# A change to a kernel

A Trainium2 kernel in raw Bass. Each change is traced through the code before it is run; then its result is given, and at the end why.

## The inputs

From the reference program:

~~~python
D_MODEL = 1024
BATCH = 1
SEQ = 1024
DEPTH = 2
DEC_BATCH = 1
DEC_SEQ = 256
PAST_LEN = 128
N_MIXERS = 2
N_CONV_LAYERS = (DEPTH + 1) // 2
N_ATTN_LAYERS = DEPTH // 2
CONV_WIDTH = 31
N_HEADS = 16
HEAD_DIM = D_MODEL // N_HEADS
N_KV_HEADS = 4
GROUP = N_HEADS // N_KV_HEADS
WINDOW = 128
BLOCK = 128
D_FF = 2752
FFN_CONV_WIDTH = 3
LN_EPS = 1e-5
NEG_BIG = -1e30
DEEPNORM_ALPHA = (2.0 * DEPTH) ** 0.25
DEEPNORM_BETA = (8.0 * DEPTH) ** -0.25
kernel_name = "hybrid_conformer_swa_convffn_encoder"
_drawn_inputs = setup_inputs
def setup_inputs(seed: int = 0) -> dict:
    key = jax.random.key(seed)
    ks = jax.random.split(key, 32)
    D, F, KVD = D_MODEL, D_FF, N_KV_HEADS * HEAD_DIM
    nA, nB = N_CONV_LAYERS, N_ATTN_LAYERS
    def nrm(k, shape, scale):
        return jax.random.normal(k, shape, jnp.float32) * scale
    def gain(k, shape):
        return 1.0 + nrm(k, shape, 0.02)
    beta = DEEPNORM_BETA
    w_k = nrm(ks[10], (nB, D, KVD), D ** -0.5)
    w_v = nrm(ks[11], (nB, D, KVD), D ** -0.5 * beta)
    return {
        "x_prompt": nrm(ks[0], (BATCH, SEQ, D), 1.0),
        "x_sample": nrm(ks[1], (DEC_BATCH, DEC_SEQ, D), 1.0),
        "conv_w_pw1": nrm(ks[2], (nA, D, 2 * D), D ** -0.5),
        "conv_b_pw1": nrm(ks[3], (nA, 2 * D), 0.02),
        "conv_w_dw": nrm(ks[4], (nA, CONV_WIDTH, D), CONV_WIDTH ** -0.5),
        "conv_b_dw": nrm(ks[5], (nA, D), 0.02),
        "conv_norm_g": gain(ks[6], (nA, D)),
        "conv_norm_b": nrm(ks[7], (nA, D), 0.02),
        "conv_w_pw2": nrm(ks[8], (nA, D, D), D ** -0.5 * beta),
        "conv_b_pw2": nrm(ks[9], (nA, D), 0.02),
        "attn_w_q": nrm(ks[12], (nB, D, N_HEADS * HEAD_DIM), D ** -0.5),
        "attn_w_kv": jnp.concatenate([w_k, w_v], axis=-1),
        "attn_w_o": nrm(ks[13], (nB, N_HEADS * HEAD_DIM, D), D ** -0.5 * beta),
        "attn_sink": nrm(ks[14], (nB, N_HEADS), 0.5),
        "ffn_w_up": nrm(ks[15], (DEPTH, D, 2 * F), D ** -0.5),
        "ffn_w_dw": nrm(ks[16], (DEPTH, FFN_CONV_WIDTH, 2 * F), FFN_CONV_WIDTH ** -0.5),
        "ffn_b_dw": nrm(ks[17], (DEPTH, 2 * F), 0.02),
        "ffn_w_down": nrm(ks[18], (DEPTH, F, D), F ** -0.5 * beta),
        "ln_mix_g": gain(ks[19], (DEPTH, D)),
        "ln_mix_b": nrm(ks[20], (DEPTH, D), 0.02),
        "ln_ffn_g": gain(ks[21], (DEPTH, D)),
        "ln_ffn_b": nrm(ks[22], (DEPTH, D), 0.02),
    }
def setup_inputs(seed=0):
    import zlib
    import numpy as np
    out = dict(_drawn_inputs(seed))
    spreads = {}
    factors = {'conv_b_pw1': 8.0,
     'conv_b_dw': 6.591,
     'conv_norm_g': 22.647,
     'conv_norm_b': 24.206,
     'conv_b_pw2': 21.607,
     'attn_sink': 8.0,
     'ffn_b_dw': 6.666}
    for name, (base, spread) in spreads.items():
        noise = np.random.default_rng([zlib.crc32(name.encode()), seed]).standard_normal(out[name].shape)
        drawn = base * np.exp(spread * noise) if base else spread * noise
        out[name] = __import__('jax').numpy.asarray(drawn.astype(out[name].dtype))
    for name, factor in factors.items():
        out[name] = (out[name] * factor).astype(out[name].dtype)
    return out
~~~

## The kernel

This version passes the check below. Parts that the changes do not touch are left out, as marked.

~~~python
from contextlib import ExitStack
import concourse.bass as bass
from concourse import mybir
F32 = mybir.dt.float32
F32R = mybir.dt.float32r
I32 = mybir.dt.int32
ALU = mybir.AluOpType
ACT = mybir.ActivationFunctionType
AX_X = mybir.AxisListType.X
P = 128
HALF = 512
RAW = 4
RING = 8
class Count:
# ... lines 15 to 23 left out
    def rounds(self, engine, count, body, per_round):
        body(0, True)
        before = self.n
# ... lines 27 to 31 left out
def trunk(nc, w, out_prompt, out_sample, residual_dram):
    D = w["x_prompt"].shape[2]
    S0, S1 = w["x_prompt"].shape[1], w["x_sample"].shape[1]
    T = S0 + S1
    TT = T // P
    KT = D // P
    T0 = S0 // P
# ... lines 39 to 56 left out
    CHUNKS = [(0, HALF), (HALF, HALF), (S0, S1)]
    assert S0 == 2 * HALF and S1 <= HALF and FR == 64 and D == 2 * HALF and HD == 64
# ... lines 59 to 63 left out
    assert 2 * PAIRS_F + 1 == FT and FT % 2 == 1
    H_STEPS = FT + 1
    H_RING = 4
    UNIT = 2
    B_PW1 = 0
# ... lines 69 to 75 stand in the diff
    N_FFN = N_UP + N_DOWN_PIECES
    RAWS_UP = 4 * FT + 2
# ... lines 78 to 85 left out
    FFN_BASE = [B_FFN0, B_FFN1]
    RAW_BASE = [B_FFN0, B_FFN1 - FEWER]
    N_RAWS = N_PIECES - 2 * FEWER
    with ExitStack() as ctx:
        def sb(name, shape, dt=F32, where=ctx):
            return where.enter_context(nc.sbuf_tensor(name, shape, dt))
# ... lines 92 to 105 left out
        with ExitStack() as a:
            gain_end = sb("gain_rows_end", [P, D], where=a)
            shift_end = sb("shift_rows_end", [P, D], where=a)
# ... lines 109 to 148 left out
        mv = sb("mean_var", [P, TT, 2])
# ... lines 150 to 207 left out
        turned = sem("tile_turned")
        turned_hi = sem("turned_hi")
        turned_lo = sem("turned_lo")
# ... lines 211 to 227 left out
        std_ready = sem("std_ready")
        conv_var = sem("conv_variances_ready")
        conv_std = sem("conv_deviations_ready")
        var_ready = sem("var_ready")
        gains_landed = sem("gains_landed")
        bias_landed = sem("bias_landed")
        ln_ready = sem("ln_ready")
        out_gained = sem("out_gained")
        inverse_ready = sem("inverse_ready")
        out_normed = sem("out_normed")
        out_ready = sem("out_ready")
# ... lines 239 to 273 left out
        down_kept = sem("ffn_down_kept")
# ... lines 275 to 300 left out
        DOWN = []
        for phase, name in enumerate(PHASES):
            m_all = range(PAIRS_F)
            h_of = {"p2": [("h", 2 * m + 1, 0) for m in m_all], "p1": [("h", 2 * m, 0) for m in m_all],
                    "p4": [("h", 2 * m + 1, HALF) for m in m_all], "p5": [("s", m, 0) for m in m_all],
                    "p6": [("s", m, 1) for m in m_all], "p7": [("s", m, 2) for m in m_all],
                    "p3": [("s", m, 3) for m in m_all], "e22": []}[name]
            w_of = {"p2": [("w", 2 * m + 1, 0) for m in m_all], "p1": [("w", 2 * m, 0) for m in m_all],
                    "p3": [("w", 2 * m + 1, 1) for m in m_all], "p5": [("t", m, 0) for m in m_all],
                    "p6": [("t", m, 1) for m in m_all], "p7": [("t", m, 2) for m in m_all],
                    "p4": [("t", m, 3) for m in m_all], "e22": []}[name]
            if name in ("p2", "p4", "e22", "p3"):
                t0, n = {"p2": (0, 0), "p4": (HALF, 0), "e22": (HALF, 1), "p3": (0, 1)}[name]
                h_of += [("h", f, t0) for f in (FT - 1, FT)]
                w_of += [("w", f, n) for f in (FT - 1, FT)]
# ... lines 316 to 332 stand in the diff
            return min(N_DOWN_PIECES, first_piece(i - 3) + 8) if i >= 4 else (3, 5, 6, 8)[i]
        def pieces_of(i):
            return range(pieces_by(i - 1) if i else 0, pieces_by(i))
# ... lines 336 to 357 left out
        for layer in range(DEPTH):
# ... lines 359 to 437 left out
        def _(sp):
# ... lines 439 to 488 left out
            def ffn_pieces(layer):
# ... lines 490 to 512 left out
                for i in range(H_ALL):
# ... lines 514 to 519 left out
                    if i >= H_RING:
                        sp.wait_ge(h_low, H_ALL * layer + i - H_RING + 1)
# ... lines 522 to 527 left out
                        sp.wait_ge(s_stored[v], 16 * PAIRS_F * (layer + 1))
                        source = s_dram[f, v]
# ... lines 530 to 537 stand in the diff
            def down_weight_sums(layer, f):
                down, done, t0 = w["ffn_w_down"][layer], 16 * PAIRS_F * layer, 4 * PAIRS_F * layer
# ... lines 540 to 555 left out
                else:
                    sp.wait_ge(tsum_ready, t0 + 4 * m + 3)
                    sp.dma_start(t_dram[m, 0], wst[0][:]).then_inc(w_stored[0], 16)
                    sp.dma_start(t_dram[m, 2], wst[1][:]).then_inc(w_stored[1], 16)
# ... lines 560 to 568 stand in the diff
                column_piece(raw_of(B_KV + j), w["attn_w_kv"][0], KVD, j, n=2, width=KVD)
            for j in range(4):
# ... lines 571 to 577 left out
            for n in range(2):
                for k in range(KT):
                    r = raw_of(B_O + n * KT + k)
                    slot_free(r)
                    for s in range(2):
                        sp.dma_start(raw[s * HD:(s + 1) * HD, r % RAW, :],
# ... lines 584 to 591 stand in the diff
        HALVES = (slice(0, HD), slice(HD, P))
        MOVED_FROM = (HALVES[1], HALVES[0])
        ROW = S0 + PAD + S1
        EARLY = 4
# ... lines 596 to 605 left out
        TILES_TO = [(c0 + n) // P for c0, n in CHUNKS]
        def last_diag(j):
            where = slice(None), j // TILES_TO[0], cols(j % TILES_TO[0])
# ... lines 609 to 611 left out
        assert (LAST_PAIRS - 1) // TILES_TO[0] < LAST_ROW
        last_glu = [part[:].rearrange("p k t -> p (k t)")[:, LAST_ROW * XW:LAST_ROW * XW + WIDE] for part in (XH, XL)]
        N_PROJ = 2 * TT
# ... lines 615 to 621 stand in the diff
            out = []
            for item in text.split(","):
                what, j = item.split()
                out.append((what, tuple(int(v) for v in j.split(".")) if "." in j else int(j)))
# ... lines 626 to 630 left out
        TAIL_ORDER_V = steps("add 0, add 1, add 2, stats 8, add 3, norm 8, stats 9, low 8, norm 9, low 9")
        @block.gpsimd
        def _(pool):
            step = Count()
            pool.memset(ident[:], 0.0).then_inc(pool_step, step.one())
            pool.wait_ge(pool_step, step.now())
            pool.affine_select(out=ident[:], in_=ident[:], compare_op=ALU.not_equal, fill=1.0, base=0,
                               pattern=[[-1, P]], channel_multiplier=1).then_inc(consts_ready, 1)
            pool.memset(eps[:, 0:1], EPS).then_inc(pool_step, step.one())
# ... lines 640 to 647 left out
            def split_low(p, hi_value):
                pool.wait_ge(piece_hi, hi_value)
                pool.tensor_tensor(WL[:, ring(p), :], raw[:, raw_of(p) % RAW, :], WH[:, ring(p), :].bitcast(F32),
                                   ALU.subtract).then_inc(piece_split, 1)
            pool.iota(dist_i[:], pattern=[[-1, 3 * P]], base=P, channel_multiplier=1).then_inc(pool_step, step.one())
            pool.wait_ge(pool_step, step.now())
            pool.tensor_copy(dist[:], dist_i[:]).then_inc(pool_step, step.one())
            pool.wait_ge(pool_step, step.now())
            pool.affine_select(out=dist[:], in_=dist[:], compare_op=ALU.is_ge, fill=FAR, base=0,
                               pattern=[[1, 3 * P]], channel_multiplier=-1).then_inc(pool_step, step.one())
            pool.wait_ge(pool_step, step.now())
# ... lines 659 to 675 left out
            def normalise_part(i, half):
                pool.wait_ge(recip_ready, 2 * i + half + 1)
                for s in range(by_vector(i, half).stop, (half + 1) * HALF_HEADS):
                    part = probs_of(i)[:, s, score_columns(ATT[i][0])]
                    ins = pool.tensor_scalar(part, part, srec[:, i % 4, s:s + 1], None, ALU.mult)
                ins.then_inc(probs_ready_pool, 1)
            def low(p, source):
                pool.wait_ge(piece_hi, p + 1)
                pool.tensor_tensor(WL[:, ring(p), :], source, WH[:, ring(p), :].bitcast(F32), ALU.subtract
# ... lines 685 to 687 left out
            def first_row_sum(layer, j):
                pool.wait_ge(res_stored[j], 16 * (RES_FFN + 2 * layer))
                pool.wait_ge(cell_turned, CELLS * layer + 2 * j + 2)
# ... lines 691 to 697 stand in the diff
                pool.wait_ge(halves_summed, 4 * layer + j + 1)
                pool.tensor_tensor(a11, a21, a11, ALU.subtract).then_inc(s2_ready, 1)
            def row_sum_3(layer, j):
                pool.wait_ge(cell_turned, CELLS * layer + 8 + j + 1)
                pool.wait_ge(s2_ready, 4 * layer + j + 1)
                pool.tensor_tensor(y[:, j, 0:HALF], y[:, j + 4, HALF:D], y[:, j, 0:HALF], ALU.subtract
                                   ).then_inc(s3_ready, 1)
            def row_sum_4(layer, j):
                pool.wait_ge(s1_ready, 4 * layer + j + 1)
                pool.wait_ge(halves_summed, 4 * layer + j + 1)
                pool.tensor_tensor(y[:, j, HALF:D], y[:, j, HALF:D], y[:, j + 4, 0:HALF], ALU.subtract
# ... lines 709 to 711 left out
            def s3(layer, m):
# ... lines 713 to 719 left out
                pool.tensor_tensor(s3_rows[:], a11, a21, ALU.subtract).then_inc(hsum_ready, 1)
            def s1(layer, m):
# ... lines 722 to 725 left out
                pool.tensor_tensor(a21, a21, a22, ALU.add).then_inc(hsum_ready, 1)
            def s2(layer, m):
                a11, a12, a21, a22 = h_halves(m)
                pool.wait_ge(hsum_ready, 4 * (PAIRS_F * layer + m) + 2)
                pool.tensor_tensor(a11, a21, a11, ALU.subtract).then_inc(hsum_ready, 1)
            def s4(layer, m):
# ... lines 732 to 734 left out
                pool.tensor_tensor(a12, a12, a11, ALU.subtract).then_inc(hsum_ready, 1)
            def t1(layer, m):
# ... lines 737 to 740 left out
                pool.tensor_tensor(b11, b12, b11, ALU.subtract).then_inc(tsum_ready, 1)
            def t3(layer, m):
# ... lines 743 to 746 left out
                pool.tensor_tensor(b12, b22, b12, ALU.subtract).then_inc(tsum_ready, 1)
            def t2(layer, m):
# ... lines 749 to 751 left out
                pool.tensor_tensor(b22, b22, b11, ALU.subtract).then_inc(tsum_ready, 1)
            def t4(layer, m):
# ... lines 754 to 757 left out
                pool.tensor_tensor(b21, b21, t2_rows, ALU.subtract).then_inc(tsum_ready, 1)
            def ffn(layer):
# ... lines 760 to 781 left out
                for f in range(1, FT + 1):
                    m = (f - 2) // 2
                    sums = {} if f == 1 else {1: s3, 3: t1, 5: t3, 6: t2} if f % 2 == 0 else {1: s1, 2: s2, 4: s4, 6: t4}
                    for j in range(ROLES):
                        if f < FT:
                            role_low(layer, f, j)
                        elif j < 3:
# ... lines 789 to 791 left out
                        if j in sums:
# ... lines 793 to 807 stand in the diff
            stretch(B_Q, B_O)
# ... lines 809 to 811 left out
            pool.wait_ge(probs_turned, 2 * KEYS_TO[LAST_UNITS])
# ... lines 813 to 820 stand in the diff
            def product(out, left, right, first, last, uses=0, more=False):
# ... lines 822 to 834 left out
                return WH[:, s, c], WL[:, s, c]
# ... lines 836 to 845 stand in the diff
                    for j in range(4):
                        mm = pe.transpose(bank[TURN_BANK[use][t] + half][:, cols(j)],
                                          y[:, t, cols(4 * half + j)], ident[:])
                    mm.then_inc(turned, 1)
            def turn_cell(layer, c):
                tile, half, _, _, _ = cell(c)
# ... lines 852 to 858 stand in the diff
                elif CELL_BANK[c] in (2, 3):
# ... lines 860 to 863 left out
            def turn_x(t):
                pe.wait_ge(x_landed[t], 16)
                turn_tile(0, t)
            pe.wait_ge(consts_ready, 2)
            for t in range(TILES_TO[0]):
                turn_x(t)
            def turn_tables():
                pe.wait_ge(consts_ready, 3)
                pe.wait_ge(tables_landed, 16 * N_TABLE_DMAS)
                pe.wait_ge(turned_lo, 2 * TILES_TO[1])
# ... lines 874 to 949 left out
            def pw1_round(i, first):
                for c in range(2):
                    for ch, (c0, n) in enumerate(CHUNKS):
                        s = 3 * c + ch
                        if first and c == 0:
                            pe.wait_ge(turned_lo, 2 * TILES_TO[ch])
# ... lines 956 to 984 left out
            for t in range(2, TT):
                if t in TILES_TO[:2]:
                    pe.wait_ge(conv_done, KT + 1 + TILES_TO.index(t))
# ... lines 988 to 991 left out
            def projection_bank(use, n, t):
                if n == 0:
                    if t >= 8:
                        pe.wait_ge(proj_kept, N_PROJ * use + t - 7)
                    return bank[t % 8]
                pe.wait_ge(proj_kept, N_PROJ * use + (t + 3 if t < 4 else TT + t - 3))
# ... lines 998 to 1006 left out
            def out_projection(base, use):
# ... lines 1008 to 1020 left out
                for t in range(TT - 2):
                    for k in range(KT):
                        project(base, use, 1, k, t)
                    if 2 <= t < 6:
                        if t == 2:
                            pe.wait_ge(proj_kept, N_PROJ * use + TT)
# ... lines 1027 to 1033 left out
            def ffn(layer):
# ... lines 1035 to 1049 left out
                def sections(f):
# ... lines 1051 to 1053 left out
                    kept, summed, first = kept0 + 4 * f, summed0 + 3 * f, f == 0
# ... lines 1055 to 1061 left out
                    def p1():
                        pe.wait_ge(piece_split, p + 2)
                        if f >= 2:
                            pe.wait_ge(up_kept, kept - 4)
# ... lines 1066 to 1075 left out
                    def p2():
# ... lines 1077 to 1084 left out
                    def p6():
                        pe.wait_ge(piece_split, p + 4)
                        pe.wait_ge(up_kept, kept + 1)
# ... lines 1088 to 1090 left out
                    def p7():
# ... lines 1092 to 1097 left out
                    def p5():
                        pe.wait_ge(piece_split, p + 6)
                        pe.wait_ge(up_kept, kept + 2)
# ... lines 1101 to 1103 left out
                    def p4():
                        pe.wait_ge(piece_split, p + 7)
                        pe.wait_ge(up_kept, kept + 3)
# ... lines 1107 to 1109 left out
                    def p3():
# ... lines 1111 to 1138 left out
                def down_bank_free(phase, j):
                    same = [q for q in range(phase) if PHASE_BANKS[q] == PHASE_BANKS[phase]]
                    if same:
                        pe.wait_ge(down_kept, N_DOWN * layer + 4 * same[-1] + j + 1)
# ... lines 1143 to 1164 left out
                def down_step(i):
                    phase, h_from, w_from, first, final = DOWN[i]
                    _, hi, lo = h_slot(i)
                    p = base + N_UP + i
                    pe.wait_ge(h_low, H_ALL * layer + i + 1)
                    pe.wait_ge(piece_split, p + 1)
                    weights = WH[:, ring(p), :], WL[:, ring(p), :]
                    for j in range(4):
                        out = bank[PHASE_BANKS[phase][j]][:]
                        if first:
                            down_bank_free(phase, j)
                        if w_from[:2] != ("w", FT):
                            mm = product(out, (hi[:, cols(j)], lo[:, cols(j)]), weights,
                                         first and not PHASE_GOES_ON[phase],
                                         final or h_from[:2] == ("h", FT - 1), uses=j == 3,
                                         more=PHASE_GOES_ON[phase])
# ... lines 1181 to 1184 left out
                    if not final:
# ... lines 1186 to 1192 stand in the diff
                    _, hi, lo = h_slot(i)
                    pe.wait_ge(h_low, H_ALL * layer + i + 1)
                    for n in range(2):
# ... lines 1196 to 1198 left out
                        for t in range(2):
                            out = bank[SMP_BANKS[2 * n + t]][:]
# ... lines 1201 to 1208 left out
                for f in range(FT):
# ... lines 1210 to 1219 stand in the diff
                        sample_step(i - N_BLOCK)
# ... lines 1221 to 1246 left out
            pe.wait_ge(down_kept, 4 * len(PHASES))
            for what, j in END_ORDER:
# ... lines 1249 to 1255 stand in the diff
                        v_projection(j)
# ... lines 1257 to 1324 left out
        def _(act):
# ... lines 1326 to 1332 left out
            def load_gains(ln, where=(gain[:], shift[:])):
                for rows, vec in zip(where, norm_vectors(ln)):
                    vec = vec.to_broadcast([P, D])
                    if len(rows.shape) == 3:
# ... lines 1337 to 1348 stand in the diff
            load_x(0, 2)
            act.wait_ge(raw_landed[1], 16)
            load_x(2, 4)
            x_high(0, 0)
            x_high(0, 1)
            act.wait_ge(raw_landed[3], 16)
            load_x(4, 7)
            x_high(0, 2)
            x_high(0, 3)
            load_x(7, TT)
            for t in range(4, TT):
                x_high(0, t)
# ... lines 1361 to 1435 left out
            def conv_deviation(t0, t1):
                act.wait_ge(conv_var, t1)
                act.activation(std[:, t0:t1], mv[:, t0:t1, 1], ACT.Sqrt, bias=eps[:, 0:1]).then_inc(conv_std, 1)
# ... lines 1439 to 1470 left out
            conv_deviation(EARLY, TT)
# ... lines 1472 to 1482 left out
            def ffn(layer):
                base, r0, mix, use = FFN_BASE[layer], RAW_BASE[layer], 2 * layer, 2 * layer + 1
                x0, y0, w0, s0 = UPS_X * layer, UPS_Y * layer, UPS_W * layer, UPS_S * layer
# ... lines 1486 to 1498 stand in the diff
                    for c in range(first, first + 4):
# ... lines 1500 to 1517 left out
                def h_part(i):
                    rows, n = h_shape(i)
                    landed_raw, hi, _ = h_slot(i)
                    act.wait_ge(h_landed[i % H_RING], 16 * (layer * len(range(i % H_RING, H_ALL, H_RING)) + i // H_RING + 1))
# ... lines 1522 to 1524 left out
                def next_high(f, j):
# ... lines 1526 to 1531 left out
                    elif j == 2:
# ... lines 1533 to 1541 left out
                def keep(out, source):
                    act.activation(out, source, ACT.Copy).then_inc(up_kept, 1)
# ... lines 1544 to 1550 stand in the diff
                    keep(gate[:, HALF:S0], bank[f % 2][:])
                def keep_p7(f):
# ... lines 1553 to 1690 left out
                silu(FT)
# ... lines 1692 to 1698 stand in the diff
                        for part in range(4):
# ... lines 1700 to 1705 left out
                        load_gains(use, GAIN_ROWS[use])
                    if tile_at(i - 1) is not None:
                        deviation(use, tile_at(i - 1))
# ... lines 1709 to 1724 stand in the diff
            def keep(out, n, scale=1.0):
# ... lines 1726 to 1729 left out
            for what, j in END_ORDER_S:
                if what == "dev":
                    deviation(1, j)
                elif what == "high":
                    x_high(1, j)
                    store_residual(j)
                elif what == "k":
# ... lines 1737 to 1793 left out
            last_tiles = range(8, TT)
# ... lines 1795 to 1802 stand in the diff
            def norm_stats(ln, t, written):
# ... lines 1804 to 1808 left out
                dve.bn_aggr(mv[:, t, :], stats[:, t % 2, :, :]).then_inc(var_ready, 1)
            def norm_apply(ln, t, between=lambda: None):
                second = ln % 2 == 0 and t >= T0
                gain_row, shift_row = (gain_end[:], shift_end[:]) if second else GAIN_ROWS[ln]
                tile = y[:, t, :]
# ... lines 1814 to 1824 stand in the diff
                                         op0=ALU.mult, op1=ALU.add).then_inc(ln_ready, 1)
# ... lines 1826 to 1832 stand in the diff
            for t in range(TT):
                x_low(0, t)
# ... lines 1835 to 1843 left out
            dve.tensor_tensor(ident_half[:], ident[:, HALVES[0]], ident[:, HALVES[1]], ALU.add).then_inc(tab_kept, 1)
# ... lines 1845 to 1861 left out
            dve.tensor_tensor(last_lo[:], last_tab[:], last_hi[:].bitcast(F32), ALU.subtract).then_inc(tab_kept, 1)
# ... lines 1863 to 1869 left out
            def conv_taps(c, i, between=lambda: None):
# ... lines 1871 to 1874 left out
                dve.tensor_tensor(parts[0][0], parts[0][0], moved[:, parts[0][1]], ALU.add).then_inc(vec_step, vs.one())
                dve.tensor_tensor(parts[1][0], parts[1][0], moved[:, parts[1][1]], ALU.add).then_inc(moved_added, 1)
# ... lines 1877 to 1899 left out
            def conv_round(i, first, last=False):
                for c in range(2):
                    if not first:
                        dve.wait_ge(conv_done, i * 2 + c - 1)
                    for ch, (c0, n) in enumerate(CHUNKS):
                        s = 3 * c + ch
                        dve.wait_ge(sig_ready, i * 6 + s + 1)
                        dve.scalar_tensor_tensor(
# ... lines 1908 to 1910 left out
                            op0=ALU.add, op1=ALU.mult).then_inc(glu_done, 1)
# ... lines 1912 to 1923 left out
            def conv_stats(t):
# ... lines 1925 to 1929 left out
                dve.bn_aggr(mv[:, t, :], stats[:, t % 2, :, :]).then_inc(conv_var, 1)
# ... lines 1931 to 1936 left out
            def silu_low(b, k):
                c0, n = CHUNKS[b]
                dve.wait_ge(silu_hi, KT * b + k + 1)
                dve.tensor_tensor(XL[:, k, c0:c0 + n], act_out[b][:, k, :], XH[:, k, c0:c0 + n].bitcast(F32),
                                  ALU.subtract).then_inc(silu_lo, 1)
            def conv_norm(t):
                dve.tensor_scalar(normed[:, t, :], normed[:, t, :], mv[:, t, 0:1], rstd[:, t:t + 1],
                                  ALU.subtract, ALU.mult).then_inc(cn_ready, 1)
# ... lines 1945 to 1961 left out
            def ffn(layer):
                use, mix, base, r0 = layer, 2 * layer, FFN_BASE[layer], RAW_BASE[layer]
# ... lines 1964 to 1966 left out
                def add(n, t):
                    m, half = n * TT + t, slice(n * HALF, (n + 1) * HALF)
                    dve.wait_ge(proj_done, N_PROJ * use + m + 1)
# ... lines 1970 to 1974 left out
                def cell_low(c):
                    _, _, into, k, at = cell(c)
                    dve.wait_ge(cell_hi, CELLS * layer + c + 1)
                    dve.tensor_tensor(into[1][:, k, at], bank[CELL_BANK[c]][:].rearrange("p (k t) -> p k t", t=P),
                                      into[0][:, k, at].bitcast(F32), ALU.subtract).then_inc(cell_lo, 1)
# ... lines 1980 to 1982 left out
                def weight_sums(f, between=lambda: None):
# ... lines 1984 to 1988 left out
                    dve.tensor_tensor(b11, b12, b11, ALU.subtract).then_inc(t_ready, 1)
                    dve.wait_ge(raw_landed[(r + 3) % RAW], landed(r + 3))
                    dve.wait_ge(t_ready, sums + 1)
                    dve.tensor_tensor(t2_sum[:], b22, b11, ALU.subtract).then_inc(t_ready, 1)
                    between()
                    dve.tensor_tensor(b12, b22, b12, ALU.subtract).then_inc(t_ready, 1)
# ... lines 1995 to 1997 left out
                    dve.tensor_tensor(b21, b21, t2_sum[:], ALU.subtract).then_inc(t_ready, 1)
                def rest_weight_sum():
# ... lines 2000 to 2003 left out
                    dve.tensor_tensor(b1, b2, b1, ALU.subtract).then_inc(t_ready, 1)
                def sum_bank(rows, b):
                    dve.tensor_tensor(rows, rows, b[:], ALU.add).then_inc(up_summed, 1)
# ... lines 2007 to 2046 left out
                def hidden(f):
# ... lines 2048 to 2052 left out
                    dve.scalar_tensor_tensor(out=up_out[f % 2][0:rows, :], in0=gate_out[0:rows, :], scalar=1.0 / ALPHA,
                                             in1=up_out[f % 2][0:rows, :], op0=ALU.mult, op1=ALU.mult).then_inc(ffn_prod, 1)
                def h_part(i):
                    rows, n = h_shape(i)
                    landed_raw, hi, lo = h_slot(i)
                    dve.wait_ge(h_high, H_ALL * layer + i + 1)
                    out = lo[:, 0:n] if rows == P else hi[FR:P, 0:n]
                    dve.tensor_tensor(out, landed_raw[0:rows, 0:n], hi[0:rows, 0:n].bitcast(F32), ALU.subtract
                                      ).then_inc(h_low, 1)
                def add_down(t, n, b, done):
# ... lines 2063 to 2065 left out
                    dve.tensor_tensor(y[:, t, half], y[:, t, half], bank[b][:], ALU.add).then_inc(down_kept, 1)
                def add_phase(phase):
                    t0, n = PHASE_SUMS[phase]
                    for j in range(4):
                        add_down(t0 + j, n, PHASE_BANKS[phase][j], 4 * phase + j + 1)
# ... lines 2071 to 2086 stand in the diff
                    if use == 0:
                        dve.wait_ge(bias_landed, 16)
                        dve.scalar_tensor_tensor(out=y[:, t, :], in0=y[:, t, :], scalar=ALPHA,
                                                 in1=pw2_bias[:], op0=ALU.mult, op1=ALU.add
                                                 ).then_inc(vec_step, vs.one())
                        dve.wait_ge(vec_step, vs.now())
                    add(0, t)
                    if use == 0 and t == 3:
                        for k in range(KT):
                            silu_low(2, k)
                for t in range(T0):
                    add_and_stats(t)
                    norm_apply(mix, t, (lambda: (cell_low(2 * t - 2), cell_low(2 * t - 1))) if 1 <= t <= 4 else lambda: None)
# ... lines 2100 to 2141 left out
                h_part(3)
# ... lines 2143 to 2163 stand in the diff
                            add_sample(j)
                        elif what == "stats":
                            down_stats(j)
                        elif what == "norm":
                            norm_apply(1, j)
                        else:
                            x_low(1, j)
                else:
# ... lines 2172 to 2174 left out
                    out_gain(8)
                    add_sample(3)
                    down_stats(9)
                    out_inverse(8)
# ... lines 2179 to 2213 left out
            def heads_low(i):
# ... lines 2215 to 2217 left out
                dve.tensor_tensor(XL[where], bank[AV_BANKS[i % 2]][:].rearrange("p (k t) -> p k t", t=P),
                                  XH[where].bitcast(F32), ALU.subtract).then_inc(av_lo, 1)
# ... lines 2220 to 2227 left out
            dve.tensor_scalar(sink_neg[:], sink[:], -1.0, None, ALU.mult).then_inc(vec_step, vs.one())
# ... lines 2229 to 2277 left out
~~~

## The check

Each version is built for the chip and then run in the instruction-level simulator with its race detector on. The run must end, and the outputs must be finite and agree with the reference within bounds. A version can fail by a data race, a semaphore race, a deadlock, NaN or inf, wrong values, a read of memory that it has not written, or a refusal by the build. The simulator fills memory that was never written with NaN and refuses most reads of bytes that still belong to an earlier tile.

## Change 1, to the kernel above

~~~diff
--- before.py
+++ after.py
@@ -69,7 +69,8 @@
     B_PW2 = B_PW1 + 2 * KT * UNIT
     B_FFN0 = B_PW2 + 2 * KT
     N_UP = ROLES * FT + 3
-    PHASES = ("p2", "p7", "p1", "p4", "p6", "e22", "p5", "p3")
+    PHASES = ("p2", "e22", "p1", "p6", "p5", "p3", "p7", "p4")
+    A_PHASES = ("p2", "p1", "p6", "p5", "p3")
     N_BLOCK = 7 * PAIRS_F + 8
     H_ALL = N_BLOCK + H_STEPS
     N_DOWN_PIECES = N_BLOCK + 2 * H_STEPS
@@ -316,17 +317,18 @@
             for q, (h_from, w_from) in enumerate(zip(h_of, w_of)):
                 DOWN.append((phase, h_from, w_from, q == 0, q == len(h_of) - 1))
         assert len(DOWN) == N_BLOCK
-        A_BANKS, B_BANKS, SMP_BANKS = (4, 3, 2, 0), (7, 5, 1, 6), (5, 1, 4, 0)
-        PHASE_BANKS = [A_BANKS if name in ("p2", "p1", "p6", "p5", "p3") else B_BANKS for name in PHASES]
+        A_BANKS, B_BANKS, SMP_BANKS = (4, 3, 2, 0), (7, 5, 1, 6), (4, 0, 5, 1)
+        PHASE_BANKS = [A_BANKS if name in A_PHASES else B_BANKS for name in PHASES]
         PHASE_GOES_ON = [name in ("p4", "p6", "p5", "p3") for name in PHASES]
         PHASE_SUMS = [{"p2": (0, 0), "p1": (0, 0), "p7": (4, 1), "p4": (4, 0), "p6": (4, 0), "e22": (4, 1),
                        "p5": (4, 1), "p3": (0, 1)}[name] for name in PHASES]
         PHASE_END = [max(i for i in range(N_BLOCK) if DOWN[i][0] == phase) for phase in range(len(PHASES))]
         N_DOWN = 4 * len(PHASES) + 4
-        LN_ORDER = [4, 5, 6, 7, 0, 1, 2, 3, 8, 9]
-        LN_STEP = [69, 72, 75, 78, 82, 85, 88, 91]
-        def position(ln, t):
-            return LN_ORDER.index(t) if ln % 2 else t
+        END_A, END_B = PHASE_END[PHASES.index("p3")], PHASE_END[PHASES.index("p4")]
+        LN_STEP = [END_A + 3 + 5 * t for t in range(4)] + [END_B + 2 + 4 * t for t in range(4)]
+        EARLY = len(LN_STEP)
+        LN_FROM = {0: 0, 2: TT + TT - EARLY}
+        assert LN_STEP[-1] + 8 < H_ALL
         def first_piece(i):
             return min(i, N_BLOCK) + 2 * max(i - N_BLOCK, 0)
         def pieces_by(i):
@@ -530,8 +532,8 @@
                     sp.dma_start(h_slot(i)[0][0:rows, 0:n], source).then_inc(h_landed[i % H_RING], 16)
                     if i == H_RING - 1:
                         store_last_weight_sum(layer, PAIRS_F)
-                    if layer == 1 and i - 7 in LN_STEP:
-                        store_out(LN_STEP.index(i - 7))
+                    if layer == 1 and i - 9 in LN_STEP:
+                        store_out(LN_STEP.index(i - 9))
             def store_last_weight_sum(layer, m):
                 sp.wait_ge(tsum_ready, 4 * PAIRS_F * layer + 4 * m)
                 sp.dma_start(t_dram[m - 1, 3], wst[0][:]).then_inc(w_stored[0], 16)
@@ -560,9 +562,8 @@
                     sp.dma_start(t_dram[m, 1], wst[2][:]).then_inc(w_stored[2], 16)
                     sp.wait_ge(w_stored[0], 2 * done + 32 * m + 16)
                     sp.dma_start(wst[0][:], down[odd, 0:HALF]).then_inc(w_landed[0], 16)
-            def store_out(place):
-                t = LN_ORDER[place]
-                sp.wait_ge(out_ready, place + 1)
+            def store_out(t):
+                sp.wait_ge(out_ready, EARLY + t + 1)
                 sp.dma_start(out_rows[t], y[:, t, :]).then_inc(out_stored, 16)
             ffn_pieces(0)
             for j in range(4):
@@ -584,8 +585,9 @@
                                      o_rows[k // GROUP, s, k % GROUP, :, n * HALF:(n + 1) * HALF]
                                      ).then_inc(raw_landed[r % RAW], 16)
             ffn_pieces(1)
-            for place in (8, 9):
-                store_out(place)
+            for t in range(TT):
+                if t >= EARLY or LN_STEP[t] + 9 >= H_ALL:
+                    store_out(t)
             sp.wait_ge(out_stored, 16 * TT)
         N_TABLE_DMAS = 8 * DEPTH + 6
         V_TAPS = TAPS - 2 * TAP_PAIRS
@@ -615,7 +617,7 @@
         GAINS_BY = [32, 96, 128, 192]
         GAIN_ROWS = [(gain[:], shift[:]), [rows[:, :, T - P:T] for rows in rows_mid], (gain[:], shift[:]),
                      (gain_end[:], shift_end[:])]
-        TURN_BANK = [[4, 6, 4, 6, 4, 6, 4, 6, 4, 4], [6] * TT]
+        TURN_BANK = [[4, 6, 4, 6, 4, 6, 4, 6, 4, 4], [2] * 4 + [6] * (TT - 4)]
         GLU_COL = [PAD, PAD + HALF, PAD + S0 + PAD]
         BLOCKS = [(0, 4), (4, 8), (8, TT)]
         def steps(text):
@@ -691,7 +693,7 @@
                 pool.tensor_tensor(y[:, j, HALF:D], y[:, j, HALF:D], y[:, j, 0:HALF], ALU.add).then_inc(halves_summed, 1)
             def row_sums_12(layer, j):
                 a11, a21, a22 = y[:, j, 0:HALF], y[:, j + 4, 0:HALF], y[:, j + 4, HALF:D]
-                pool.wait_ge(ln_ready, TT * 2 * layer + j + 5)
+                pool.wait_ge(ln_ready, LN_FROM[2 * layer] + j + 5)
                 pool.wait_ge(res_stored[j + 4], 16 * (RES_FFN + 2 * layer))
                 pool.tensor_tensor(a21, a21, a22, ALU.add).then_inc(s1_ready, 1)
                 pool.wait_ge(s1_ready, 4 * layer + j + 1)
@@ -793,15 +795,15 @@
                             sums[j](layer, m if f % 2 == 0 else m)
                 for d in range(5, N_DOWN_PIECES):
                     down_low(d)
-                    if layer == 1:
-                        for place, step in enumerate(LN_STEP):
-                            if d == pieces_by(step + 4) - 1:
-                                add_shift(place)
-            def add_shift(place):
-                t = LN_ORDER[place]
-                pool.wait_ge(gains_landed, GAINS_BY[3])
-                pool.wait_ge(out_normed, place + 1)
-                pool.tensor_tensor(y[:, t, :], y[:, t, :], shift_end[:], ALU.add).then_inc(out_ready, 1)
+                    for t, step in enumerate(LN_STEP):
+                        if d == pieces_by(step + 4) - 1:
+                            add_shift(layer, t)
+            def add_shift(layer, t):
+                use = 2 * layer + 1
+                tile = y[:, t, :] if layer else y[:, t, :].rearrange("p (k t) -> p k t", t=P)
+                pool.wait_ge(gains_landed, GAINS_BY[use])
+                pool.wait_ge(out_normed, EARLY * layer + t + 1)
+                pool.tensor_tensor(tile, tile, GAIN_ROWS[use][1], ALU.add).then_inc(out_ready, 1)
             stretch(RING, B_FFN0)
             ffn(0)
             stretch(B_KV, B_Q)
@@ -813,8 +815,8 @@
             pool.wait_ge(av_done, KEYS_TO[LAST_UNITS])
             stretch(B_O, B_FFN1)
             ffn(1)
-            for place in (8, 9):
-                add_shift(place)
+            for t in (8, 9):
+                add_shift(1, t)
         @block.tensor
         def _(pe):
             owed = [False]
@@ -836,10 +838,11 @@
             def xpart(k, c0, n):
                 return XH[:, k, c0:c0 + n], XL[:, k, c0:c0 + n]
             def turn_tile(use, t):
-                place = position(use, t)
-                before = [s for s in range(place) if TURN_BANK[use][s] == TURN_BANK[use][t]]
-                if use > 0:
-                    pe.wait_ge(ln_ready, TT + place + 1)
+                before = [s for s in range(t) if TURN_BANK[use][s] == TURN_BANK[use][t]]
+                if use > 0 and t < EARLY:
+                    pe.wait_ge(out_ready, t + 1)
+                elif use > 0:
+                    pe.wait_ge(ln_ready, TT + t - EARLY + 1)
                 for half in range(2):
                     if before:
                         pe.wait_ge(turned_lo, 2 * (TT * use + before[-1]) + half + 1)
@@ -852,7 +855,7 @@
                 if 8 <= c < 24:
                     pe.wait_ge((s2_ready, s3_ready, s1_ready, s4_ready)[c // 4 - 2], 4 * layer + c % 4 + 1)
                 else:
-                    pe.wait_ge(ln_ready, TT * 2 * layer + tile + 1)
+                    pe.wait_ge(ln_ready, LN_FROM[2 * layer] + tile + 1)
                 before = [b for b in range(c) if CELL_BANK[b] == CELL_BANK[c]]
                 if before:
                     pe.wait_ge(cell_lo, CELLS * layer + before[-1] + 1)
@@ -1186,7 +1189,7 @@
                         mm.then_inc(h_used, 1)
                 def sample_bank_free(u):
                     b = SMP_BANKS[u]
-                    phase = len(PHASES) - 1 if b in A_BANKS else PHASES.index("e22")
+                    phase = PHASES.index("p3" if b in A_BANKS else "p4")
                     pe.wait_ge(down_kept, N_DOWN * layer + 4 * phase + PHASE_BANKS[phase].index(b) + 1)
                 def sample_step(f):
                     i = N_BLOCK + f
@@ -1210,10 +1213,11 @@
                     sections(f)
                 rest()
                 for i in range(H_ALL):
-                    if layer == 0 and i - 1 in LN_STEP:
-                        if i - 1 == LN_STEP[0]:
-                            pe.wait_ge(down_kept, 4 * (PHASES.index("e22") + 1))
-                        turn_tile(1, LN_ORDER[LN_STEP.index(i - 1)])
+                    if layer == 0 and i - 3 in LN_STEP:
+                        t = LN_STEP.index(i - 3)
+                        if t % 4 == 0:
+                            pe.wait_ge(down_kept, 4 * (PHASES.index("p4" if t else "p3") + 1))
+                        turn_tile(1, t)
                     if i < N_BLOCK:
                         down_step(i)
                     else:
@@ -1249,7 +1253,7 @@
                 if what == "turn":
                     turn_tile(1, j)
                 else:
-                    pe.wait_ge(turned_lo, 2 * (TT + ((8, 8, TT)[j[1]] if what == "k" else position(1, j) + 1)))
+                    pe.wait_ge(turned_lo, 2 * (TT + (TILES_TO[j[1]] if what == "k" else j + 1)))
                     if what == "k":
                         channel_projection(B_KV + 4 + 2 * j[0], j[1])
                     else:
@@ -1337,12 +1341,12 @@
                         vec = vec.rearrange("p (k t) -> p k t", t=P)
                     act.dma_start(rows, vec).then_inc(gains_landed, 16)
             def deviation(ln, t):
-                act.wait_ge(var_ready, TT * ln + position(ln, t) + 1)
+                act.wait_ge(var_ready, TT * ln + t + 1)
                 act.activation(std[:, t:t + 1], mv[:, t, 1:2], ACT.Sqrt, bias=eps[:, 1 if ln else 0:][:, 0:1]
                                ).then_inc(std_ready, 1)
             def x_high(use, t):
                 for half in range(2):
-                    act.wait_ge(turned, 2 * (TT * use + position(use, t)) + half + 1)
+                    act.wait_ge(turned, 2 * (TT * use + t) + half + 1)
                     act.activation(XH[:, 4 * half:4 * half + 4, cols(t)],
                                    bank[TURN_BANK[use][t] + half][:].rearrange("p (k t) -> p k t", t=P), ACT.Copy
                                    ).then_inc(turned_hi, 1)
@@ -1486,13 +1490,13 @@
                 tiles0 = (FT + 1) * layer
                 stored = RES_FFN + 2 * layer
                 def keep_residual(t):
-                    act.wait_ge(ln_ready, TT * mix + t + 1)
+                    act.wait_ge(ln_ready, LN_FROM[mix] + t + 1)
                     store_residual(t)
                 def cell_high(c):
                     _, _, into, k, at = cell(c)
                     act.wait_ge(cell_turned, CELLS * layer + c + 1)
                     if c == 24:
-                        act.wait_ge(ln_ready, TT * (mix + 1))
+                        act.wait_ge(ln_ready, LN_FROM[mix] + TT)
                     act.activation(into[0][:, k, at], bank[CELL_BANK[c]][:].rearrange("p (k t) -> p k t", t=P),
                                    ACT.Copy).then_inc(cell_hi, 1)
                 def cells_high(first):
@@ -1544,7 +1548,7 @@
                 def keep_p1(f):
                     act.wait_ge(ffn_x, x0 + 4 * f + 1)
                     if f == 0:
-                        act.wait_ge(ln_ready, TT * mix + T0)
+                        act.wait_ge(ln_ready, LN_FROM[mix] + T0)
                     keep(gate[:, 0:HALF], bank[f % 2][:])
                 def keep_u2(f):
                     act.wait_ge(ffn_x, x0 + 4 * f + 2)
@@ -1692,7 +1696,7 @@
                 store_h(FT)
                 for i in range(H_RING, H_ALL):
                     def tile_at(step):
-                        return LN_ORDER[LN_STEP.index(step)] if step in LN_STEP else None
+                        return LN_STEP.index(step) if step in LN_STEP else None
                     if i == 2 * H_RING:
                         act.wait_ge(*h_kept(layer, FT - 1))
                         act.wait_ge(*h_kept(layer, FT))
@@ -1709,16 +1713,16 @@
                     for d in pieces_of(i):
                         down_high(d)
                     h_part(i)
-                    if layer == 0 and tile_at(i - 5) is not None:
-                        x_high(1, tile_at(i - 5))
-                        store_residual(tile_at(i - 5))
-                    if layer == 1 and tile_at(i - 2) is not None:
-                        scale_out(tile_at(i - 2))
+                    if tile_at(i - 2) is not None:
+                        scale_out(layer, tile_at(i - 2))
+                    if layer == 0 and tile_at(i - 7) is not None:
+                        x_high(1, tile_at(i - 7))
+                        store_residual(tile_at(i - 7))
             def store_residual(t):
                 act.dma_start(residual_rows[t], y[:, t, :]).then_inc(res_stored[t], 16)
-            def scale_out(t):
-                act.wait_ge(out_gained, position(3, t) + 1)
-                act.wait_ge(inverse_ready, position(3, t) + 1)
+            def scale_out(layer, t):
+                act.wait_ge(out_gained, EARLY * layer + t + 1)
+                act.wait_ge(inverse_ready, EARLY * layer + t + 1)
                 act.activation(y[:, t, :], y[:, t, :], ACT.Copy, scale=rstd[:, t:t + 1]).then_inc(out_normed, 1)
             ffn(0)
             unit = 0
@@ -1795,8 +1799,8 @@
             for t in last_tiles:
                 deviation(3, t)
                 if t - 1 in last_tiles:
-                    scale_out(t - 1)
-            scale_out(TT - 1)
+                    scale_out(1, t - 1)
+            scale_out(1, TT - 1)
         @block.vector
         def _(dve):
             vs = Count()
@@ -1814,11 +1818,11 @@
                 if ln == 1:
                     tile = tile.rearrange("p (k t) -> p k t", t=P)
                 dve.wait_ge(gains_landed, GAINS_BY[ln] + (32 if second else 0))
-                dve.wait_ge(var_ready, TT * ln + position(ln, t) + 1)
+                dve.wait_ge(var_ready, TT * ln + t + 1)
                 dve.scalar_tensor_tensor(out=tile, in0=tile, scalar=mv[:, t, 0:1], in1=gain_row,
                                          op0=ALU.subtract, op1=ALU.mult).then_inc(vec_step, vs.one())
                 between()
-                dve.wait_ge(std_ready, TT * ln + position(ln, t) + 1)
+                dve.wait_ge(std_ready, TT * ln + t + 1)
                 dve.reciprocal(rstd[:, t:t + 1], std[:, t:t + 1]).then_inc(vec_step, vs.one())
                 dve.wait_ge(vec_step, vs.now())
                 dve.scalar_tensor_tensor(out=tile, in0=tile, scalar=rstd[:, t:t + 1], in1=shift_row,
@@ -1826,7 +1830,7 @@
             def x_low(use, t):
                 for half in range(2):
                     k = slice(4 * half, 4 * half + 4)
-                    dve.wait_ge(turned_hi, 2 * (TT * use + position(use, t)) + half + 1)
+                    dve.wait_ge(turned_hi, 2 * (TT * use + t) + half + 1)
                     dve.tensor_tensor(XL[:, k, cols(t)],
                                       bank[TURN_BANK[use][t] + half][:].rearrange("p (k t) -> p k t", t=P),
                                       XH[:, k, cols(t)].bitcast(F32), ALU.subtract).then_inc(turned_lo, 1)
@@ -2071,16 +2075,17 @@
                 def add_sample(u):
                     add_down(8 + u % 2, u // 2, SMP_BANKS[u], 4 * len(PHASES) + u + 1)
                 def down_stats(t):
-                    kept = 4 * len(PHASES) + t - 5 if t >= 8 else 4 * PHASES.index("p5" if t >= 4 else "p3") + t % 4 + 1
+                    kept = 4 * len(PHASES) + t - 5 if t >= 8 else 4 * PHASES.index("p4" if t >= 4 else "p3") + t % 4 + 1
                     norm_stats(mix + 1, t, (down_kept, N_DOWN * layer + kept))
                 def out_gain(t):
-                    dve.wait_ge(gains_landed, GAINS_BY[3])
-                    dve.wait_ge(var_ready, TT * 3 + position(3, t) + 1)
-                    dve.scalar_tensor_tensor(out=y[:, t, :], in0=y[:, t, :], scalar=mv[:, t, 0:1],
-                                             in1=gain_end[:], op0=ALU.subtract, op1=ALU.mult
+                    tile = y[:, t, :] if layer else y[:, t, :].rearrange("p (k t) -> p k t", t=P)
+                    dve.wait_ge(gains_landed, GAINS_BY[mix + 1])
+                    dve.wait_ge(var_ready, TT * (mix + 1) + t + 1)
+                    dve.scalar_tensor_tensor(out=tile, in0=tile, scalar=mv[:, t, 0:1],
+                                             in1=GAIN_ROWS[mix + 1][0], op0=ALU.subtract, op1=ALU.mult
                                              ).then_inc(out_gained, 1)
                 def out_inverse(t):
-                    dve.wait_ge(std_ready, TT * 3 + position(3, t) + 1)
+                    dve.wait_ge(std_ready, TT * (mix + 1) + t + 1)
                     dve.reciprocal(rstd[:, t:t + 1], std[:, t:t + 1]).then_inc(inverse_ready, 1)
                 for t in range(TT):
                     dve.wait_ge(res_landed[t], 16 * (2 * use + 1))
@@ -2143,21 +2148,17 @@
                 hidden(FT)
                 for i in range(H_RING, H_ALL):
                     def tile_at(step):
-                        return LN_ORDER[LN_STEP.index(step)] if step in LN_STEP else None
+                        return LN_STEP.index(step) if step in LN_STEP else None
                     h_part(i)
                     if i - 2 in PHASE_END:
                         add_phase(PHASE_END.index(i - 2))
                     if tile_at(i) is not None:
                         down_stats(tile_at(i))
-                        if layer == 1:
-                            out_gain(tile_at(i))
+                        out_gain(tile_at(i))
                     if tile_at(i - 1) is not None:
-                        if layer == 0:
-                            norm_apply(1, tile_at(i - 1))
-                        else:
-                            out_inverse(tile_at(i - 1))
-                    if layer == 0 and tile_at(i - 6) is not None:
-                        x_low(1, tile_at(i - 6))
+                        out_inverse(tile_at(i - 1))
+                    if layer == 0 and tile_at(i - 8) is not None:
+                        x_low(1, tile_at(i - 8))
                 if layer == 0:
                     for what, j in TAIL_ORDER_V:
                         if what == "add":
~~~

### Trace

1. The diff, in order.
- Phases: `PHASES` reordered, `A_PHASES` new, `SMP_BANKS` now (4, 0, 5, 1).
- Tables: `LN_ORDER` and `position` go; `LN_STEP` is redefined; `EARLY = len(LN_STEP)` and `LN_FROM` come.
- SP: `store_out(t)` on `out_ready`, issued at i-9.
- `TURN_BANK[1]`: banks 2,3 for tiles 0-3, banks 6,7 for the rest.
- Pool: `row_sums_12` uses `LN_FROM`; `add_shift(layer, t)` runs in both layers.
- PE: `turn_tile` waits, `turn_cell`, `sample_bank_free`, turn at i-3, END waits.
- ACT: `deviation`, `x_high`, `keep_residual`, `cell_high`, `keep_p1`, `scale_out(layer, t)`.
- DVE: `norm_apply`, `x_low`, `down_stats`, `out_gain`, `out_inverse`, loop offsets.

2. Sizes. D_FF 2752 is 21.5 tiles of 128, so FT = 21 and PAIRS_F = 10. H_STEPS = 22, N_BLOCK = 78, H_ALL = 100. Steps by phase: p2 0-11, e22 12-13, p1 14-23, p6 24-33, p5 34-43, p3 44-55, p7 56-65, p4 66-77. That totals 78, as asserted. END_A = 55 and END_B = 77. `LN_STEP` = [58, 63, 68, 73, 79, 83, 87, 91], and 91 + 8 = 99 < 100 holds.

3. Does accumulation survive the new order? In the A banks, p6, p5 and p3 go on from p1. In the B banks, e22 is followed by p7, which starts fresh, and p4 goes on from p7. `down_bank_free` waits on the last earlier phase with the same banks: for p7 that is phase 1, `down_kept` 4+j+1. The chains hold the same products as before: p7 goes to (4,1) and p7+p4 to (4,0). No transpose or sample step falls into the B banks before p4 ends. The Trainium skill says that a matmul without `first_mm` adds where the bit is set, so here the synchronised read between two phases of a chain does not disturb the sum.

4. Are y tiles finished when their statistics are taken? Tiles 0-3 need p2, p1 and p3. `add_phase` for p3 runs at DVE i = 57, `down_stats(0)` at 58. Tiles 4-7 need p4: `add_phase` at i = 79 stands before `down_stats(4)` in the same trip, which waits on `down_kept`. This closes.

5. Do turning and sample banks collide? Tile 0 turns at PE i = 61 into banks 2,3, after `down_kept` >= 4*(5+1) = 24, so all A banks are read. Tile 4 turns at i = 82 into banks 6,7 after `down_kept` 32. Samples use banks 4,0,5,1, disjoint from both, freed by p3 or p4.

6. `ln_ready` counting: norm 0 gives 10, and layer 0's norm 1 now comes only from "norm 8" and "norm 9", giving 12 in total. `LN_FROM[2]` = 10+10-8 = 12, evaluated while `EARLY` is 8. That agrees.

7. Does the chain for tile 0 of layer 0 advance? DVE: stats and `out_gain` at 58, `out_inverse` at 59. ACT: `deviation` at 59, `scale_out` at 60. Pool: `pieces_by(62)` = 59+8 = 67, so `add_shift` follows `down_low(66)`. Piece 66 takes the ring slot of piece 58, which PE has finished before standing at i = 61. ACT's `down_high(66)` at trip 62 needs nothing from PE step 61 through the printed lines. `out_ready` reaches 1 and the turn goes ahead. ACT `x_high` is at 65, DVE `x_low` at 66. The gain load stands in ACT's trip i = 8 (`if i == 2 * H_RING:`), and its landing wait is `GAINS_BY[1]`.

8. What value does `EARLY` have inside the engine bodies? The diff binds `EARLY = len(LN_STEP)`, which is 8, in the body of `trunk`. Further down, after the SP function and before the Pool one, stands the untouched line `EARLY = 4`, beside `ROW = S0 + PAD + S1`. It has the same indentation and the same function scope, so it is a rebinding. `conv_deviation(EARLY, TT)` needs that 4. The Pool, PE, ACT and DVE functions are defined after it and therefore read 4, whether the block runs them at once or later. SP may still read 8, or 4 if bodies run late.

9. Effect on `turn_tile(1, t)`. For t = 0..3, `t < EARLY` is true and the wait is `out_ready` t+1, as step 7 followed. At t = 4 the test `4 < 4` is false, so PE takes `pe.wait_ge(ln_ready, TT + t - EARLY + 1)` = 10+4-4+1 = 11.

10. Can `ln_ready` reach 11 then? After norm 0 it stands at 10. In the DVE loop of layer 0 `norm_apply(1, ...)` is gone; only `out_gain` and `out_inverse` remain for tiles 0-7, and they raise other semaphores. The 11th increment is "norm 8" in `TAIL_ORDER_V`, after the loop to i = 99. PE issues the turn of tile 4 at i = 82, before sample steps 82..99. ACT stops at i = 86 in `x_high(1, 4)`, needing `turned`; DVE stops at i = 87 in `x_low(1, 4)`, needing `turned_hi` from ACT. Even without those, "add 0" needs the sample products that PE has not issued. The cycle PE -> DVE tail -> PE is closed, on every schedule.

11. Other uses of the wrong value come later: layer 1's `out_gained`, `inverse_ready`, `out_normed` and `out_ready` thresholds would be 4 too low against the 8 increments of layer 0, letting engines pass early. These lie in layer 1, never reached. In layer 0 `EARLY * layer` is zero, so `scale_out` and `add_shift` wait on correct values.

12. Ranking. Steps 3 to 7 show no earlier fault in the printed lines. The certain one is the name collision: PE is expected to stand for ever at tile 4's turn in layer 0, waiting for `ln_ready` 11, with ACT and DVE behind it. The early waits of layer 1 would be races but come after. The forecast is a deadlock.

Verdict before the run: it deadlocks (chance of passing: 3 in 100).

### Result

The version deadlocked.

~~~text
DeadlockException: Deadlock detected!
simulate(): machine quiescent with 33 timeline(s) still parked — deadlock:
  core 0 I-1083: parked on SemWait { wait: SyncWait { sync_type: semaphore, id: 105, ant_name: Some("piece_split"), wait_mode: sem_ge_imm, wait_value: Some(313), wait_reg: None }, receive_overhead_ns: 0 }
  core 0 I-11556: parked on SemWait { wait: SyncWait { sync_type: semaphore, id: 151, ant_name: Some("ln_ready"), wait_mode: sem_ge_imm, wait_value: Some(11), wait_reg: None }, receive_overhead_ns: 29 }
  core 0 I-22114: parked on SemWait { wait: SyncWait { sync_type: semaphore, id: 106, ant_name: Some("piece_used"), wait_mode: sem_ge_imm, wait_value: Some(305), wait_reg: None }, receive_overhead_ns: 8 }
[cut]
~~~

## Trying a fix

Steps 8 to 10 found it: the printed `ln_ready` wait for 11 is tile 4's turn, taken with `EARLY = 4`. The excerpt is cut. A repair must give the new constant its own name; left-out lines may need the old one, so all printed new uses move.

~~~diff
--- before.py
+++ after.py
@@ -327,6 +327,6 @@
         END_A, END_B = PHASE_END[PHASES.index("p3")], PHASE_END[PHASES.index("p4")]
         LN_STEP = [END_A + 3 + 5 * t for t in range(4)] + [END_B + 2 + 4 * t for t in range(4)]
-        EARLY = len(LN_STEP)
-        LN_FROM = {0: 0, 2: TT + TT - EARLY}
+        LOOP_TILES = len(LN_STEP)
+        LN_FROM = {0: 0, 2: TT + TT - LOOP_TILES}
         assert LN_STEP[-1] + 8 < H_ALL
         def first_piece(i):
@@ -564,5 +564,5 @@
                     sp.dma_start(wst[0][:], down[odd, 0:HALF]).then_inc(w_landed[0], 16)
             def store_out(t):
-                sp.wait_ge(out_ready, EARLY + t + 1)
+                sp.wait_ge(out_ready, LOOP_TILES + t + 1)
                 sp.dma_start(out_rows[t], y[:, t, :]).then_inc(out_stored, 16)
             ffn_pieces(0)
@@ -587,5 +587,5 @@
             ffn_pieces(1)
             for t in range(TT):
-                if t >= EARLY or LN_STEP[t] + 9 >= H_ALL:
+                if t >= LOOP_TILES or LN_STEP[t] + 9 >= H_ALL:
                     store_out(t)
             sp.wait_ge(out_stored, 16 * TT)
@@ -803,5 +803,5 @@
                 tile = y[:, t, :] if layer else y[:, t, :].rearrange("p (k t) -> p k t", t=P)
                 pool.wait_ge(gains_landed, GAINS_BY[use])
-                pool.wait_ge(out_normed, EARLY * layer + t + 1)
+                pool.wait_ge(out_normed, LOOP_TILES * layer + t + 1)
                 pool.tensor_tensor(tile, tile, GAIN_ROWS[use][1], ALU.add).then_inc(out_ready, 1)
             stretch(RING, B_FFN0)
@@ -840,8 +840,8 @@
             def turn_tile(use, t):
                 before = [s for s in range(t) if TURN_BANK[use][s] == TURN_BANK[use][t]]
-                if use > 0 and t < EARLY:
+                if use > 0 and t < LOOP_TILES:
                     pe.wait_ge(out_ready, t + 1)
                 elif use > 0:
-                    pe.wait_ge(ln_ready, TT + t - EARLY + 1)
+                    pe.wait_ge(ln_ready, TT + t - LOOP_TILES + 1)
                 for half in range(2):
                     if before:
@@ -1722,6 +1722,6 @@
                 act.dma_start(residual_rows[t], y[:, t, :]).then_inc(res_stored[t], 16)
             def scale_out(layer, t):
-                act.wait_ge(out_gained, EARLY * layer + t + 1)
-                act.wait_ge(inverse_ready, EARLY * layer + t + 1)
+                act.wait_ge(out_gained, LOOP_TILES * layer + t + 1)
+                act.wait_ge(inverse_ready, LOOP_TILES * layer + t + 1)
                 act.activation(y[:, t, :], y[:, t, :], ACT.Copy, scale=rstd[:, t:t + 1]).then_inc(out_normed, 1)
             ffn(0)
~~~

Tiles 4 to 7 now wait on `out_ready` 5 to 8, and tiles 8 and 9 on `ln_ready` 11 and 12. Layer 1's thresholds start after layer 0's 8 increments, and `conv_deviation(EARLY, TT)` keeps its 4. The risk is a fault that the deadlock hid: the earlier turns write `XH` and `XL` sooner, and the left-out lines that load the gains or use banks 2 and 3 afterwards cannot be checked. A pass is more likely than not. Chance of passing: 80 in 100.

The patched version passed the check.

The run confirms that the wait for 11 at tile 4 is gone and that no hidden fault stops this check; the patched version was not run on a chip. The patch cures the fault and gives up nothing of the change. Renaming the later `EARLY = 4` with its reads would do as well, but left-out lines may read it. The layer 1 thresholds and the SP lines were never tested alone.

## Why change 1 failed

The deciding rule is Python scoping: a nested body that reads a name of the enclosing function gets the value bound when the body runs, so the later of two bindings serves every body defined after it. Before the change `trunk` had one printed binding of `EARLY`, the 4 that `conv_deviation` needs, so nothing collided.

The cycle is made of semaphore waits in the program itself, so a chip would hang too (not run).

The trace in hindsight. The forecast of a deadlock was right, and by the real cause. Steps 8, 9 and 10 decided it.

Step 10 is likely false in "ACT stops at i = 86 in `x_high(1, 4)`". In that trip `down_high(d)` for pieces 94 and 95 comes first, and piece 94 needs the ring slot of piece 86, which the unissued step 82 frees. The parked `piece_used` wait fits a stop before `x_high`. "DVE stops at i = 87" likely falls with it, since `h_part` on DVE waits on `h_high` first. The body of `down_high` is left out.

Step 11 counts `out_ready` among the thresholds that are 4 too low without a condition. In layer 1 only SP's `store_out` waits on it, so this holds only if the SP body ran after `EARLY = 4`, which step 8 left open. None of these layer 1 waits was reached in the failing run; the patched version counts them with `LOOP_TILES`. Step 7 leaned on earlier gain loads in left-out lines, which `GAINS_BY[1]` counts too.

To carry over. When a change adds a constant in a long Python function whose nested bodies read it later, search the whole function for another binding of that name, then evaluate every use of it, branch tests as well as semaphore thresholds, with the value that the bodies see.
